# A change to a kernel

A Trainium2 kernel in Tile. Each change is traced through the code before it is run; then its result is given, and at the end why.

## The inputs

From the reference program:

~~~python
D_MODEL = 1024
BATCH = 1
SEQ = 512
DEPTH = 1
HEAD_DIM = 64
ATTN_HEADS = 8
DILATION_GROUPS = ((128, 1), (512, 4), (2048, 16))
N_GROUPS = len(DILATION_GROUPS)
ATTN_WIDTH = ATTN_HEADS * HEAD_DIM
QKV_WIDTH = N_GROUPS * ATTN_WIDTH
BLOCK = 128
ROPE_THETA = 10000.0
NEG_INF = -1e30
SSM_GROUP = 16
SSM_GROUPS = 32
SSM_WIDTH = SSM_GROUP * SSM_GROUPS
SSM_STATE = 64
DT_MIN = 1e-3
DT_MAX = 1e-1
N_BRANCH = 2
IN_WIDTH = 3 * QKV_WIDTH + SSM_WIDTH + N_BRANCH * D_MODEL
D_FF = -(-(8 * D_MODEL) // (3 * 256)) * 256
DN_ALPHA = (2.0 * DEPTH) ** 0.25
DN_BETA = (8.0 * DEPTH) ** -0.25
LN_EPS = 1e-5
kernel_name = "dilated_attn_s5_gated_hybrid_deepnorm"
~~~

The reference program's inputs, by name, type and shape:

~~~text
x: float32 [1, 512, 1024]
w_in: float32 [1, 1024, 7168]
b_gate: float32 [1, 2, 1024]
w_attn_br: float32 [1, 512, 1024]
w_ssm_br: float32 [1, 512, 1024]
w_out: float32 [1, 1024, 1024]
ssm_a_re: float32 [1, 32, 64]
ssm_a_im: float32 [1, 32, 64]
ssm_log_dt: float32 [1, 32]
ssm_b_re: float32 [1, 32, 64, 16]
ssm_b_im: float32 [1, 32, 64, 16]
ssm_c_re: float32 [1, 32, 16, 64]
ssm_c_im: float32 [1, 32, 16, 64]
ssm_d: float32 [1, 512]
w_glu: float32 [1, 512, 1024]
ln1_g: float32 [1, 1024]
ln1_b: float32 [1, 1024]
w_ff_gate: float32 [1, 1024, 2816]
w_ff_up: float32 [1, 1024, 2816]
w_ff_down: float32 [1, 2816, 1024]
ln2_g: float32 [1, 1024]
ln2_b: float32 [1, 1024]
~~~

## The kernel

This version passes the check below. Parts that the changes do not touch are left out, as marked.

~~~python
import math
from collections import deque
from contextlib import ExitStack
import numpy as np
import concourse.bass as bass
import concourse.tile as tile
from concourse import mybir
F32 = mybir.dt.float32
F32R = mybir.dt.float32r
I32 = mybir.dt.int32
AF = mybir.ActivationFunctionType
ALU = mybir.AluOpType
P = 128
S = 512
D = 1024
KT = D // P
NTT = S // P
DFF = 2816
NFF = DFF // P
NH = 8
NPAIR = 4
NG = 32
NGP = 16
ALPHA = 2.0 ** 0.25
EPS = 1e-5
RND = 12582912.0
NEG = -1e30
STEPS = [("u", 0, un, c) for un in range(2) for c in range(2)]
# ... lines 29 to 33 left out
N_GLU = len(STEPS)
N_BR = N_GLU + 4
N_OUT = N_BR + 8
N_FF = N_OUT + 8
N_DOWN = N_FF + 2 * NFF
NLAST = 4
A0, A1 = 17, 35
class Later:
    def __init__(self, eng):
        self.eng, self.ops = eng, deque()
    def __getattr__(self, name):
        fn = getattr(self.eng, name)
        return lambda *a, **k: self.ops.append((fn, a, k))
    def take(self, n):
        while n > 0 and self.ops:
            fn, a, k = self.ops.popleft()
            fn(*a, **k)
            n -= 1
    def take_from(self, other, n):
        for _ in range(n):
            self.ops.append(other.ops.popleft())
    def interleave(self, *others):
        sizes = [len(o.ops) for o in others]
        while any(o.ops for o in others):
            o = max(((len(o.ops) / max(s, 1), -j) for j, (o, s) in enumerate(zip(others, sizes))))
            self.ops.append(others[-o[1]].ops.popleft())
class Weights:
    def __init__(self, nc, pool, split):
        self.nc, self.split_to = nc, split
        self.units, self.raw, self.views = [], {}, {}
        self.free = deque((pool, n) for n in range(3))
        self.held = deque()
        self.pool = pool
        self.n_dma = self.n_split = 0
    def add(self, src, k, slot=None):
        self.units.append((src, k, slot))
    def load(self):
        m = self.n_dma
        if m == len(self.units):
            return
        self.n_dma += 1
        self.raw[m] = self.pool.tile([P, 2048], F32, tag="wraw", name=f"raw{m}", bufs=2)
        self.nc.sync.dma_start(self.raw[m], self.units[m][0])
    def take_slot(self, n):
        pool, j = self.free.popleft()
        self.held.append((pool, j))
        hi = pool.tile([P, 1024], F32R, tag=f"whi{j}", name=f"whi{j}_{n}", bufs=1)
        lo = pool.tile([P, 1024], F32R, tag=f"wlo{j}", name=f"wlo{j}_{n}", bufs=1)
        return hi, lo
    def put(self, n, hi, lo):
        k = self.units[n // 2][1]
        self.views[n] = tuple(z.rearrange("p (k c) -> p k c", k=k) for z in (hi, lo))
    def split(self):
        n = self.n_split
        if n == 2 * len(self.units):
            return
        self.n_split += 1
        m, u = divmod(n, 2)
        slot = self.units[m][2]
        if slot is None:
            hi, lo = self.take_slot(n)
        else:
            z = slot(f"w{n}", F32R)
            hi, lo = z[:, 0:1024], z[:, 1024:2048]
        self.split_to(hi, lo, self.raw[m][:, 1024 * u : 1024 * (u + 1)])
        self.put(n, hi, lo)
        if u == 1:
            del self.raw[m]
            self.load()
    def release(self):
        self.free.append(self.held.popleft())
        self.split()
def emit(ctx, tc, i, out):
    nc = tc.nc
    pe, dve, act, pool, sp = nc.tensor, nc.vector, nc.scalar, nc.gpsimd, nc.sync
    cp = ctx.enter_context(tc.tile_pool(name="cp", bufs=1))
    wp = ctx.enter_context(tc.tile_pool(name="wp", bufs=1))
    ap_ = ctx.enter_context(tc.tile_pool(name="ap_", bufs=4))
    ps = ctx.enter_context(tc.tile_pool(name="ps", bufs=1, space=bass.MemoryType.PSUM))
    dr = ctx.enter_context(tc.tile_pool(name="dr", bufs=1, space=bass.MemoryType.DRAM))
    def bank(n, name):
        return ps.tile([P, 512], F32, tag=f"b{n}", name=name)
    def ring(*ns):
        state = [0]
        def nxt(name):
            state[0] += 1
            return bank(ns[(state[0] - 1) % len(ns)], name)
        return nxt
    dense, scores, turned, outs = ring(0, 1, 2), ring(3, 4), ring(5, 6), ring(7)
    def split(hi, lo, src, scale=None):
        if scale is None:
            act.copy(hi, src)
            dve.tensor_tensor(lo, src, hi.bitcast(F32), op=ALU.subtract)
        else:
            act.mul(hi, src, scale)
            dve.scalar_tensor_tensor(lo, src, scale, hi.bitcast(F32), op0=ALU.mult, op1=ALU.subtract)
    def mm3(dst, a, b, first, last):
        pe.matmul(dst, a[0], b[0], start=first, stop=False)
        pe.matmul(dst, a[0], b[1], start=False, stop=False)
        pe.matmul(dst, a[1], b[0], start=False, stop=last)
    def act_pair(name):
        hi = [ap_.tile([P, 4, 512], F32R, tag="act", name=f"{name}_hi{j}") for j in range(2)]
        lo = [ap_.tile([P, 4, 512], F32R, tag="act", name=f"{name}_lo{j}") for j in range(2)]
        return hi, lo
    def kslice(pair, k, cols=slice(None)):
        return pair[0][k // 4][:, k % 4, cols], pair[1][k // 4][:, k % 4, cols]
    pa_ctx = ExitStack()
    pa = pa_ctx.enter_context(tc.tile_pool(name="pa", bufs=1))
    at = pa_ctx.enter_context(tc.tile_pool(name="at", bufs=2))
    def big(n, name, dt=F32):
        return pa.tile([P, 2048], dt, tag=f"big{n}", name=name)
    def gat(n, name, dt=F32):
        return pa.tile([P, 2048], dt, tag=f"gat{n}", name=name)
    w = Weights(nc, wp, split)
    w.add(None, 8)
    for n in range(2, N_GLU, 2):
        kind, g, un, _ = STEPS[n]
        if kind == "u":
# ... lines 152 to 155 left out
            w.add(i["w_in"][2 + 6 * g + 2 * "kqv".index(kind) + un], 4 if kind == "v" else 8)
    for un in range(2):
        w.add(i["w_glu"][un], 4)
    for un in range(4):
        w.add(i["w_br"][un], 4)
    for un in range(2):
        w.add(i["w_out"][un], 2)
    for un in range(2, 4):
        w.add(i["w_out"][un], 2, lambda name, dt: ffslot(name, dt))
    for f in range(NFF):
        w.add(i["w_gu"][f], 8)
    for f in range(NFF // 2):
        w.add(i["w_dn"][f], 1)
    warm = at.tile([P, 512], F32, tag="tv", name="warm")
    pool.memset(warm, 0.0)
    wb_ = dense("warm_b")
    wact = at.tile([P, 1], F32, tag="wact", name="wact", bufs=1)
    act.activation(wact, warm[:, 0:1], AF.Exp)
    for _ in range(4):
        pe.matmul(wb_, warm[:, 0:P], warm, start=True, stop=True)
    ident = cp.tile([P, P], F32, name="ident")
    xr = [big(4 + j, f"x_raw{j}") for j in range(2)]
    xp = act_pair("x")
    small = pa.tile([P, 3, NGP], F32, name="small")
    wu0 = big(0, "wu0_raw").rearrange("p (e k c) -> p e k c", e=2, k=8)
    wu0_src = i["w_in"][0].rearrange("p (e k c) -> p e k c", e=2, k=8)
    sp.dma_start(xr[0][:, 0:1024], i["xT"][:, 0:1024])
    act.dma_start(wu0[:, :, 0:4], wu0_src[:, :, 0:4])
    sp.dma_start(small, i["ssm_small"])
    sp.dma_start(xr[0][:, 1024:2048], i["xT"][:, 1024:2048])
    act.dma_start(wu0[:, :, 4:8], wu0_src[:, :, 4:8])
    sp.dma_start(xr[1][:, 0:1024], i["xT"][:, 2048:3072])
    sp.dma_start(xr[1][:, 1024:2048], i["xT"][:, 3072:4096])
    w.n_dma = 1
    w.n_split = 2
    w.load()
    rope = pa.tile([P, 2, 512], F32, name="rope")
    masks = pa.tile([P, 2, 256], F32, name="masks")
    bgate = pa.tile([P, 16], F32, name="bgate")
# ... lines 195 to 197 left out
    dmat = pa.tile([P, 8, 16], F32, name="dmat")
    sp.dma_start(sm, i["ssm_bc"])
    w.load()
    sp.dma_start(dmat, i["dmat"])
    sp.dma_start(bgate, i["bgate"])
    sp.dma_start(ident, i["ident"])
    sp.dma_start(rope, i["rope"])
    sp.dma_start(masks, i["masks"])
    late = Later(dve)
    t16s = big(8, "t16s").rearrange("p (n g) -> p n g", g=NGP)
    n16 = iter(range(128))
    def t16():
        return t16s[:, next(n16), :]
    def ts(o, a, s1, op0, s2=None, op1=None, eng=dve):
        if s2 is None:
            eng.tensor_scalar(o, a, s1, None, op0=op0)
        else:
            eng.tensor_scalar(o, a, s1, s2, op0=op0, op1=op1)
    def stt(o, a, s1, b, op0, op1, eng=dve):
        eng.scalar_tensor_tensor(o, a, s1, b, op0=op0, op1=op1)
    def tt(o, a, b, op, eng=dve):
        eng.tensor_tensor(o, a, b, op=op)
    def nearest(o, a, scale, eng):
        ts(o, a, scale, ALU.mult, eng=eng)
        ts(o, o, RND, ALU.add, eng=eng)
        ts(o, o, RND, ALU.subtract, eng=eng)
    def exp16(o, a, eng):
        w0, w1, w2, w3, w4, w5 = (t16() for _ in range(6))
        wi = t16().bitcast(I32)
        wj = t16().bitcast(I32)
        ts(w0, a, -160.0, ALU.max, 140.0, ALU.min, eng=eng)
        nearest(w1, w0, 1.4426950408889634, eng)
        stt(w2, w1, -0.693359375, w0, ALU.mult, ALU.add, eng=eng)
        ts(w4, w1, 0.5, ALU.mult, eng=eng)
        stt(w2, w1, 2.12194440e-4, w2, ALU.mult, ALU.add, eng=eng)
        ts(w4, w4, RND, ALU.add, eng=eng)
        ts(w3, w2, 1.9875691500e-4, ALU.mult, eng=eng)
        ts(w4, w4, RND, ALU.subtract, eng=eng)
        stt(w3, w3, 1.3981999507e-3, w2, ALU.add, ALU.mult, eng=eng)
        tt(w5, w1, w4, ALU.subtract, eng=eng)
        stt(w3, w3, 8.3334519073e-3, w2, ALU.add, ALU.mult, eng=eng)
        ts(wi, w4, 127.0, ALU.add, 8388608.0, ALU.mult, eng=eng)
        stt(w3, w3, 4.1665795894e-2, w2, ALU.add, ALU.mult, eng=eng)
        ts(wj, w5, 127.0, ALU.add, 8388608.0, ALU.mult, eng=eng)
        stt(w3, w3, 1.6666665459e-1, w2, ALU.add, ALU.mult, eng=eng)
        stt(w3, w3, 5.0000001201e-1, w2, ALU.add, ALU.mult, eng=eng)
        tt(w3, w3, w2, ALU.mult, eng=eng)
        stt(w3, w3, 1.0, w2, ALU.add, ALU.add, eng=eng)
        tt(w3, w3, wi.bitcast(F32), ALU.mult, eng=eng)
        tt(o, w3, wj.bitcast(F32), ALU.mult, eng=eng)
    def sincos16(a, parts):
        n, y, y2, s, c, q0, q1, q2, p0, p1 = (t16() for _ in range(10))
        r0, r1 = Later(dve), Later(dve)
        nearest(n, a, 0.6366197723675814, r0)
        stt(y, n, -1.5703125, a, ALU.mult, ALU.add, eng=r0)
# ... lines 253 to 255 left out
        tt(y2, y, y, ALU.mult, eng=r0)
        ts(s, y2, -1.9515295891e-4, ALU.mult, eng=r0)
        ts(c, y2, 2.443315711809948e-5, ALU.mult, eng=r0)
        stt(s, s, 8.3321608736e-3, y2, ALU.add, ALU.mult, eng=r0)
        stt(c, c, -1.388731625493765e-3, y2, ALU.add, ALU.mult, eng=r0)
        stt(s, s, -1.6666654611e-1, y2, ALU.add, ALU.mult, eng=r0)
        stt(c, c, 4.166664568298827e-2, y2, ALU.add, ALU.mult, eng=r0)
        tt(s, s, y, ALU.mult, eng=r0)
        stt(c, c, -0.5, y2, ALU.add, ALU.mult, eng=r0)
        tt(s, s, y, ALU.add, eng=r0)
        ts(c, c, 1.0, ALU.add, eng=r0)
        for _ in range(3):
            r1.ops.append(r0.ops.popleft())
        ts(q1, n, -0.5, ALU.add, eng=r1)
        nearest(q1, q1, 0.5, r1)
        stt(q2, q1, -2.0, n, ALU.mult, ALU.add, eng=r1)
        ts(q0, q1, -0.5, ALU.add, eng=r1)
        nearest(q0, q0, 0.5, r1)
        stt(q1, q0, -2.0, q1, ALU.mult, ALU.add, eng=r1)
        ts(q0, q2, -1.0, ALU.mult, 1.0, ALU.add, eng=r1)
        ts(q1, q1, -2.0, ALU.mult, 1.0, ALU.add, eng=r1)
        late.take_from(r1, 3)
        late.interleave(r0, r1, *parts)
        so, co = t16(), t16()
        tt(so, q0, s, ALU.mult, eng=late)
        tt(co, q0, c, ALU.mult, eng=late)
        tt(p0, q2, c, ALU.mult, eng=late)
        tt(p1, q2, s, ALU.mult, eng=late)
        tt(so, so, p0, ALU.add, eng=late)
        tt(co, co, p1, ALU.subtract, eng=late)
        tt(so, so, q1, ALU.mult, eng=late)
        tt(co, co, q1, ALU.mult, eng=late)
        return so, co
    def cmul(eng, dst_r, dst_i, ar, ai, br, bi, t0, t1):
        eng.tensor_tensor(dst_r, ar, br, op=ALU.mult)
        eng.tensor_tensor(t0, ai, bi, op=ALU.mult)
        eng.tensor_tensor(dst_i, ar, bi, op=ALU.mult)
        eng.tensor_tensor(t1, ai, br, op=ALU.mult)
        eng.tensor_tensor(dst_r, dst_r, t0, op=ALU.subtract)
        eng.tensor_tensor(dst_i, dst_i, t1, op=ALU.add)
    def bc(a, n):
        return a.unsqueeze(2).broadcast_to([P, NGP, n])
    ptmp = pa.tile([P, 2, NGP, 4], F32, name="ptmp")
    def powers(t, eng):
        for n0 in (1, 2, 4):
            lim = min(t.shape[3], 2 * n0 + 1)
            s, m = slice(n0 + 1, lim), lim - n0 - 1
            cmul(eng, t[:, 0, :, s], t[:, 1, :, s], t[:, 0, :, 1 : m + 1], t[:, 1, :, 1 : m + 1],
                 bc(t[:, 0, :, n0], m), bc(t[:, 1, :, n0], m), ptmp[:, 0, :, :m], ptmp[:, 1, :, :m])
    are, aim, ldt = (small[:, j, :] for j in range(3))
    dtt, er, cr, ci, den, w0, w1, w2, w3, w4 = (t16() for _ in range(10))
    pw = pa.tile([P, 2, NGP, 9], F32, name="pw")
    a8 = pa.tile([P, 2, NGP, 8], F32, name="a8")
    a64 = pa.tile([P, 2, NGP], F32, name="a64")
    neg = pa.tile([P, 2, NGP], F32, name="neg")
    pwn = pa.tile([P, NGP, 8], F32, name="pwn")
    a8n, a64n = neg[:, 0], neg[:, 1]
    ar1, ai1 = pw[:, 0, :, 1], pw[:, 1, :, 1]
    la, lb = Later(dve), Later(dve)
    exp16(dtt, ldt, la)
    tt(den, are, are, ALU.mult, eng=lb)
    tt(w0, aim, aim, ALU.mult, eng=lb)
    for z in (pw, a8):
        lb.memset(z[:, 0, :, 0], 1.0)
        lb.memset(z[:, 1, :, 0], 0.0)
    tt(den, den, w0, ALU.add, eng=lb)
    ts(bgate, bgate, 0.5, ALU.mult, eng=lb)
    lb.reciprocal(den, den)
    late.interleave(la, lb)
    tt(er, are, dtt, ALU.mult, eng=late)
    tt(dtt, aim, dtt, ALU.mult, eng=late)
    exp16(er, er, la)
    so, co = sincos16(dtt, [la])
    tt(ar1, er, co, ALU.mult, eng=late)
    tt(ai1, er, so, ALU.mult, eng=late)
    ts(w1, ar1, -1.0, ALU.add, eng=la)
    tt(w2, ai1, aim, ALU.mult, eng=la)
    tt(ci, ai1, are, ALU.mult, eng=la)
    tt(cr, w1, are, ALU.mult, eng=la)
    tt(w3, w1, aim, ALU.mult, eng=la)
    tt(cr, cr, w2, ALU.add, eng=la)
    tt(ci, ci, w3, ALU.subtract, eng=la)
    tt(cr, cr, den, ALU.mult, eng=la)
    tt(ci, ci, den, ALU.mult, eng=la)
    powers(pw, lb)
    bb = pa.tile([P, 2, NGP, 16], F32, name="bb")
    btmp = [zt[:, 256 * j : 256 * (j + 1)].rearrange("p (g h) -> p g h", g=NGP) for j in range(2)]
    b_raw = sm[:, 0].rearrange("p r (g h) -> p r g h", h=16)
    c_raw = sm[:, 1].rearrange("p r (g h) -> p r g h", h=16)
    cmul(la, bb[:, 0], bb[:, 1], bc(cr, 16), bc(ci, 16), b_raw[:, 0], b_raw[:, 1], *btmp)
    late.interleave(la, lb)
    ts(pwn, pw[:, 1, :, 0:8], -1.0, ALU.mult, eng=late)
    n_powers = len(late.ops)
    def step_powers():
        late.tensor_copy(a8[:, :, :, 1], pw[:, :, :, 8])
        powers(a8, late)
        cmul(late, a64[:, 0], a64[:, 1], a8[:, 0, :, 7], a8[:, 1, :, 7], a8[:, 0, :, 1], a8[:, 1, :, 1],
             ptmp[:, 0, :, 0], ptmp[:, 1, :, 0])
        ts(a8n, a8[:, 1, :, 1], -1.0, ALU.mult, eng=late)
        ts(a64n, a64[:, 1], -1.0, ALU.mult, eng=late)
    w.put(0, *w.take_slot(0))
    w.put(1, *w.take_slot(1))
    for q in range(4):
        for k in (2 * q, 2 * q + 1):
            split(xp[0][k // 4][:, k % 4, :], xp[1][k // 4][:, k % 4, :], xr[k // 4][:, 512 * (k % 4) : 512 * (k % 4) + 512])
            if q < 2:
                e, ks = k % 2, slice(4 * q, 4 * q + 4)
                split(w.views[e][0][:, ks], w.views[e][1][:, ks], wu0[:, e, ks])
            late.take(3)
    zds = [at.tile([P, 512], F32, tag="tv", name=f"zd{j}") for j in range(2)]
    def outer(eng, dst, a, b, bn, gh):
        nq = 1 if eng is pool else 2
        n = 8 // nq
        for q in range(nq):
# ... lines 370 to 372 left out
            z = (zt if nq == 1 else zds[q]).rearrange("p (g j h) -> p g j h", g=n, j=8)
            ar, ai = (a[:, r, gs].unsqueeze(2).broadcast_to(sh) for r in range(2))
            br, bi = (b[:, r, gs, 0:8].unsqueeze(3).broadcast_to(sh) for r in range(2))
            dre, dim = dst[:, ds, 0], dst[:, ds, 1]
            eng.tensor_tensor(dre, ar, br, op=ALU.mult)
            eng.tensor_tensor(z, ai, bi, op=ALU.mult)
            eng.tensor_tensor(dre, dre, z, op=ALU.subtract)
            if bn is not None:
                bm = bn[:, gs, 0:8].unsqueeze(3).broadcast_to(sh)
                eng.tensor_tensor(dim, ar, bm, op=ALU.mult)
            else:
# ... lines 384 to 386 left out
    def by_group(t):
        return t.rearrange("p (g r j h) -> p g r j h", g=8, r=2, j=8)
# ... lines 389 to 393 left out
    def pool_half():
        outer(pool, zss[0], bb, pw[:, :, :, 1:9], None, 0)
        outer(pool, cat[0], c_raw, pw, pwn, 0)
    def turn_b():
        for r in range(2):
            for par in range(2):
                sp.dma_start(bb2[64 * r : 64 * r + 64, par], bb[64 * par : 64 * par + 64, r])
    def turn_c(gh):
        ca[gh] = gat(1 + gh, f"cas{gh}").rearrange("p (a g e) -> p a g e", a=2, g=8)
        tf = cat[gh].rearrange("p g r j h -> p r g (j h)")
        for r in range(2):
            for par in range(2):
                sp.dma_start(ca[gh][64 * r : 64 * r + 64, par], tf[64 * par : 64 * par + 64, r])
    def make_pm(gh):
        pmT[gh] = big((0, 7)[gh], f"pmT{gh}").rearrange("p (g r m) -> p g r m", g=8, r=2)
        zf = zss[gh].rearrange("p g r j h -> p (g r) (j h)")
        pf = pmT[gh].rearrange("p g r m -> p (g r m)")
        for q in range(4):
            b = scores(f"pt{gh}{q}")
            for e in range(4):
                pe.transpose(b[:, 128 * e : 128 * e + 128], zf[:, 4 * q + e, :], ident)
            act.copy(pf[:, 512 * q : 512 * (q + 1)], b)
    kdr = dr.tile([NG, 16, 240], F32, name="kdr")
    tm = [None, None]
    def make_k():
        zer = pa.tile([16, 1, 112], F32, name="zer")
        pool.memset(zer, 0.0)
        sp.dma_start(kdr.rearrange("g h e -> h g e")[:, :, 0:112], zer.broadcast_to([16, NG, 112]))
        ksb = big(1, "ksb")[:, 0:1024].rearrange("p (a e) -> p a e", a=8)
        for q2 in range(2):
            b = turned(f"kb{q2}")
            for gq in range(4 * q2, 4 * q2 + 4):
                for q in range(4):
                    g = 4 * gq + q
                    gp, par = g // 2, g % 2
                    pe.matmul(b[32 * q : 32 * q + 16, 128 * (gq % 4) : 128 * (gq % 4) + 128],
                              bb2[:, par, gp, :], ca[gp // 8][:, par, gp % 8, :],
                              start=True, stop=True, tile_position=(0, 32 * q))
            for q in range(4):
                rows = slice(32 * q, 32 * q + 16)
                act.copy(ksb[rows, 4 * q2 : 4 * q2 + 4, :], b[rows].rearrange("p (g e) -> p g e", g=4))
        for q in range(4):
            rows = slice(32 * q, 32 * q + 16)
            dve.tensor_tensor(ksb[rows, :, 0:16], ksb[rows, :, 0:16], dmat[rows], op=ALU.add)
            sp.dma_start(kdr.rearrange("(a q) h e -> q h a e", q=4)[q][:, :, 112:240], ksb[rows])
        for j in range(2):
            tm[j] = big((6, 0)[j], f"tm{j}").rearrange("p (g m) -> p g m", g=16)
        for j in range(8):
            for h in range(2):
                sp.dma_start(tm[h][16 * (7 - j) : 16 * (7 - j) + 16],
                             kdr.rearrange("g h e -> h g e")[:, 16 * h : 16 * h + 16, 16 * (7 - j) : 16 * (7 - j) + 128])
    def proj_tile(ws, name, mid=None):
        b = dense(name)
        for k in range(KT):
            if k == 4 and mid:
                mid()
            mm3(b, (ws[0][:, k, :], ws[1][:, k, :]), kslice(xp, k), k == 0, k == KT - 1)
        return b
    udr = dr.tile([512, 512], F32, name="udr")
    ydr = dr.tile([512, 512], F32, name="ydr")
    ssm = {}
    def u_evac(b, n):
        act.copy(ssm["usb"][:, n, :].rearrange("p (j c) -> p c j", j=8), b.rearrange("p (c j) -> p c j", j=8))
    def u_first():
        ssm["usb"] = big(1, "usb").rearrange("p (q t) -> p q t", q=4)
        bs = [dense(f"pu0{e}") for e in range(2)]
        for q in range(4):
            for e in range(2):
                for k in (2 * q, 2 * q + 1):
                    mm3(bs[e], (w.views[e][0][:, k, :], w.views[e][1][:, k, :]), kslice(xp, k), k == 0, k == KT - 1)
        for e in range(2):
            u_evac(bs[e], e)
    def u_turn():
        sp.dma_start(udr.rearrange("(q p) t -> p q t", p=P), ssm["usb"])
        ssm["ut"] = big(2, "ut").rearrange("p (g c) -> p g c", g=NG)
        for j in range(8):
            sp.dma_start(ssm["ut"][16 * (7 - j) : 16 * (7 - j) + 16],
                         udr.rearrange("(g h) (j c) -> j h g c", h=16, j=8)[j])
    def state_inputs(r):
        ut = ssm["ut"]
        if r == 0:
            ssm["sst"] = big(8, "sst").rearrange("p (r g c) -> p r g c", r=2, g=NGP)
        for hf in range(2):
            b = (scores, turned)[r](f"sb{r}{hf}")
            for gp in range(8 * hf, 8 * hf + 8):
                for par in range(2):
                    pe.matmul(b[64 * par : 64 * par + 64, 64 * (gp % 8) : 64 * (gp % 8) + 64],
                              pmT[hf][:, gp % 8, r, 64 * par : 64 * par + 64], ut[:, 2 * gp + par, :],
                              start=True, stop=True)
            act.copy(ssm["sst"][:, r, 8 * hf : 8 * hf + 8, :], b.rearrange("p (g c) -> p g c", g=8))
    gx = pa.tile([P, 2, 8, NGP], F32, name="gx")
    e1 = pa.tile([P, 2, NGP], F32, name="e1")
    e2 = pa.tile([P, 2, NGP], F32, name="e2")
    def scan():
        sv = ssm["sst"].rearrange("p r g (b s) -> p r g b s", s=8)
        c1, c2 = (zt[:, 256 * j : 256 * (j + 1)].rearrange("p (r g b) -> p r g b", r=2, g=NGP) for j in range(2))
        sh4 = [P, 2, NGP, 8]
        m_r = a8[:, 0, :, 1].unsqueeze(1).unsqueeze(3).broadcast_to(sh4)
        m_i, m_n = (z.unsqueeze(2).broadcast_to(sh4[:1] + sh4[2:]) for z in (a8[:, 1, :, 1], a8n))
        for s in range(1, 8):
            last, cur = sv[:, :, :, :, s - 1], sv[:, :, :, :, s]
# ... lines 495 to 500 left out
        pool.tensor_copy(gx[:, :, 1, :], sv[:, :, :, 0, 7])
        q_r = a64[:, 0].unsqueeze(1).broadcast_to([P, 2, NGP])
        for b in range(1, 7):
            pool.tensor_tensor(e1, gx[:, :, b], q_r, op=ALU.mult)
# ... lines 505 to 509 left out
        hsh = [P, NGP, 8, 8]
        gr, gi = (gx[:, r].rearrange("p b g -> p g b").unsqueeze(3).broadcast_to(hsh) for r in range(2))
        qr, qi = (a8[:, r].unsqueeze(2).broadcast_to(hsh) for r in range(2))
        cmul(late, hst[:, 0], hst[:, 1], gr, gi, qr, qi,
             *(z.rearrange("p (g b s) -> p g b s", g=NGP, b=8) for z in (zt, prep[:, 0:1024])))
        for r in range(2):
            late.tensor_tensor(hst[:, r, :, :, 1:8], hst[:, r, :, :, 1:8], sv[:, r, :, :, 0:7], op=ALU.add)
        ssm["hst"] = hst
    def turn_s():
        late.take(100)
        h2 = big(8, "h2").rearrange("p (a g c) -> p a g c", a=2, g=NGP)
        hf = ssm["hst"].rearrange("p r g b s -> p r g (b s)")
        for r in range(2):
            for par in range(2):
                sp.dma_start(h2[64 * r : 64 * r + 64, par], hf[64 * par : 64 * par + 64, r])
        ssm["h2"] = h2
    def ssm_out(q):
        if q == 0:
            ssm["ysb"] = gat(0, "ysb").rearrange("p (g c) -> p g c", g=NG)
        ysb, ut, h2 = ssm["ysb"], ssm["ut"], ssm["h2"]
        b = turned(f"yb{q}")
        for gl in range(8):
            g = 8 * q + gl
            gp, par = g // 2, g % 2
            d = b[:, 64 * gl : 64 * gl + 64]
            pe.matmul(d, tm[g // 16][:, g % 16, :], ut[:, g, :], start=True, stop=False)
            pe.matmul(d, ca[gp // 8][:, par, gp % 8, :], h2[:, par, gp, :], start=False, stop=True)
        y2 = at.tile([P, 512], F32, tag="sw", name=f"y2_{q}")
# ... lines 538 to 541 left out
        stt(ysb[:, 8 * q : 8 * q + 8, :].rearrange("p g c -> p (g c)"), y2, 1.0, b, ALU.add, ALU.mult)
    def turn_y():
        yv = ydr.rearrange("(g h) (i c) -> i h g c", h=16, i=8)
        for j in range(8):
            sp.dma_start(yv[j], ssm["ysb"][16 * j : 16 * j + 16])
        ssm["ych"] = gat(3, "ych")
        sp.dma_start(ssm["ych"].rearrange("p (q t) -> p q t", q=4), ydr.rearrange("(q p) t -> p q t", p=P))
    st = [pa.tile([P, 2, 4, NH], F32, name=f"st{j}") for j in range(2)]
    oa = [None, None]
    def qk_tile(dv, ws, g, hp, name, mid):
        b = proj_tile(ws, f"p{name}{hp}", mid)
        sw = at.tile([P, 512], F32, tag="sw", name=f"sw{name}{hp}")
        cq = at.tile([P, 512], F32, tag="cq", name=f"cq{name}{hp}")
        dve.stream_shuffle(sw, b, list(range(16, 32)) + list(range(16)))
        tt(cq, b, rope[:, 0, :], ALU.mult)
        (dve if g < 2 else pool).tensor_tensor(sw, sw, rope[:, 1, :], op=ALU.mult)
        if g == 0:
            tt(dv[:, hp, :], cq, sw, ALU.add)
        else:
            tt(dv[:, hp, :].rearrange("p (r n) -> p n r", r=4), cq.rearrange("p (n r) -> p n r", r=4),
               sw.rearrange("p (n r) -> p n r", r=4), ALU.add)
# ... lines 563 to 578 left out
    def attn_keys(kind, blk):
        if kind == 0:
            return [(qkv[0], kb) for kb in range(max(blk - 1, 0), blk + 1)]
        return [(qkv[1], blk), (qkv[2], blk)]
    def attn_scores(kind, h, b2):
        hp, hh = h // 2, h % 2
# ... lines 585 to 605 left out
        for blk, ks, n, so, mk in pts:
            sx = at.tile([P, 256], F32, tag="sx", name=f"sx{kind}{h}{blk}")
            pt = at.tile([P, 256], F32, tag="pt", name=f"pt{kind}{h}{blk}")
            mneg, zsum = st[kind][:, 0, blk, h : h + 1], st[kind][:, 1, blk, h : h + 1]
            dve.tensor_tensor_reduce(sx[:, :n], so, mk, -0.125, 3e38, ALU.add, ALU.min, mneg)
            act.activation(pt[:, :n], sx[:, :n], AF.Exp, bias=mneg, scale=-1.0, accum_out=zsum)
            res.append((blk, ks, n, pt))
        units[kind, h, b2] = res
    def attn_turn(kind, h, b2):
# ... lines 615 to 620 left out
        tv = at.tile([P, 512], F32, tag="tv", name=f"tv{kind}{h}{b2}")
        if pts[0][2] == 256:
            act.copy(tv, tb)
        else:
            act.copy(tv[:, 0:128], tb[:, 0:128])
            act.copy(tv[:, 256:512], tb[:, 256:512])
        units[kind, h, b2] = pts, tv
    def attn_values(kind, h, b2):
        hp, hh = h // 2, h % 2
        pts, tv = units.pop((kind, h, b2))
        if hh == 0 and b2 == 0:
            units["o", kind] = outs(f"o{kind}{hp}")
        ob = units["o", kind]
        for e, (blk, ks, n, _) in enumerate(pts):
            for c, (z, kb) in enumerate(ks):
                o = 256 * e + 128 * c
                pe.matmul(ob[64 * hh : 64 * hh + 64, 128 * blk : 128 * blk + 128],
                          z[2][:, kb, 64 * h : 64 * h + 64], tv[:, o : o + 128],
                          start=(c == 0), stop=(c == len(ks) - 1))
        if hh == 1 and b2 == 1:
            if hp == 0:
                oa[kind] = big((8, 3)[kind], f"oa{kind}").rearrange("p (q t) -> p q t", q=4)
            act.copy(oa[kind][:, hp, :], ob)
    merged = {}
    def merge_stats():
        sel = at.tile([8, NPAIR, P], F32, tag="sw", name="sel")
        sp.dma_start(sel, i["sel"])
        stt_ = big(0, "sts")
        sts = [[stt_[0:8, 512 * (2 * k + e) : 512 * (2 * k + e + 1)] for e in range(2)] for k in range(2)]
        for kind in range(2):
            for e in range(2):
# ... lines 652 to 654 left out
                if kind == 0:
                    dve.tensor_copy(sts[kind][e], b[0:8])
                else:
                    dve.tensor_copy(sts[kind][e].rearrange("p (n r) -> p r n", r=4),
                                    b[0:8].rearrange("p (r n) -> p r n", r=4))
        mg = at.tile([8, 512], F32, tag="sw", name="mg")
        zg = at.tile([8, 512], F32, tag="cq", name="zg")
        tt(mg, sts[0][0], sts[1][0], ALU.min)
        for kind in range(2):
            tt(sts[kind][0], mg, sts[kind][0], ALU.subtract)
            act.activation(sts[kind][0], sts[kind][0], AF.Exp)
            tt(sts[kind][1], sts[kind][0], sts[kind][1], ALU.mult)
        tt(zg, sts[0][1], sts[1][1], ALU.add)
        dve.reciprocal(zg, zg)
        selr = at.tile([8, NPAIR, P], F32R, tag="tv", name="selr")
        dve.tensor_copy(selr, sel)
        hl = big(2, "whl", F32R)
        whl = [[hl[0:8, 512 * (2 * k + e) : 512 * (2 * k + e + 1)] for e in range(2)] for k in range(2)]
        for kind in range(2):
            tt(sts[kind][0], sts[kind][0], zg, ALU.mult)
            split(whl[kind][0], whl[kind][1], sts[kind][0])
        merged.update(sel=selr, w=whl)
        for j, n in ((5, "h"), (6, "l")):
            merged[n] = big(j, f"at{n}", F32R).rearrange("p (q t) -> p q t", q=4)
    def merge_pair(hp):
        wb = [turned(f"wb{hp}{k}") for k in range(2)]
        for kind in range(2):
            for e in range(2):
                pe.matmul(wb[kind], merged["sel"][:, hp, :], merged["w"][kind][e], start=(e == 0), stop=(e == 1))
        tt(oa[0][:, hp, :], oa[0][:, hp, :], wb[0], ALU.mult)
        a1 = at.tile([P, 512], F32, tag="cq", name=f"a1{hp}")
        tt(a1.rearrange("p (n r) -> p n r", r=4), oa[1][:, hp, :].rearrange("p (r n) -> p n r", r=4),
           wb[1].rearrange("p (n r) -> p n r", r=4), ALU.mult)
        tt(a1, a1, oa[0][:, hp, :], ALU.add)
        split(merged["h"][:, hp, :], merged["l"][:, hp, :], a1)
    gts = [None] * 4
    def gate_tile(ws, un, c, mid):
        ch = 2 * un + c
        if ch % 4 == 0:
            gts[ch // 4] = gat((1, 2, 0, 3)[ch // 4], f"gt{ch // 4}").rearrange("p (q t) -> p q t", q=4)
        b = proj_tile(ws, f"pg{ch}", mid)
        act.activation(gts[ch // 4][:, ch % 4, :], b, AF.Tanh, bias=bgate[:, ch : ch + 1], scale=0.5)
    gluin = {}
    def split_y():
        yh, yl = (big(j, f"y{n}", F32R) for j, n in ((4, "h"), (1, "l")))
        split(yh, yl, ssm["ych"], 0.5)
        gluin["y"] = [z.rearrange("p (q t) -> p q t", q=4) for z in (yh, yl)]
    qkv = [None] * 3
    fill = {}
    def at_step(n, fn, *a):
        fill.setdefault(n, []).append((fn, a))
    def run_fill(n):
        for fn, a in fill.pop(n, ()):
            fn(*a)
    def at_dve():
        outer(late, zss[1], bb, pw[:, :, :, 1:9], None, 1)
        outer(late, cat[1], c_raw, pw, pwn, 1)
        step_powers()
    for n in range(5, 18):
        at_step(0.5 * n, late.take, 4)
    at_step(3.5, u_turn)
    at_step(4, turn_b)
    at_step(5.5, make_pm, 0)
    at_step(6, make_pm, 1)
    at_step(7, state_inputs, 0)
    at_step(7.5, state_inputs, 1)
    at_step(8, turn_c, 0)
    at_step(8, turn_c, 1)
    at_step(8.5, scan)
    at_step(10.5, make_k)
    for n in range(28, 31):
        at_step(0.5 * n, late.take, 3)
    at_step(15, turn_s)
    for q in range(4):
        at_step(17.5 + 0.5 * q, ssm_out, q)
    at_step(19.5, turn_y)
    order = [(2 * hp + hh, b2) for hp in range(NPAIR) for b2 in range(2) for hh in range(2)]
    for kind, first in ((0, A0), (1, A1)):
        for j, o in enumerate(order):
            at_step(first + j + 2, attn_values, kind, *o)
            at_step(first + j + 1, attn_turn, kind, *o)
            at_step(first + j, attn_scores, kind, *o)
    at_step(51.5, split_y)
    at_step(53, merge_stats)
    for hp in range(NPAIR):
        at_step(N_GLU - 1 + hp + 0.5, merge_pair, hp)
    late.take(20)
    w.split()
    u_first()
    late.take(25)
    w.release()
    w.release()
    late.take(200)
    pool_half()
    at_dve()
    for n in range(2, N_GLU):
        kind, g, un, c = STEPS[n]
        def mid(n=n):
            run_fill(n)
        if kind == "u":
            u_evac(proj_tile(w.views[n], f"pu{un}{c}", mid), 2 * un + c)
        elif kind == "g":
            gate_tile(w.views[n], un, c, mid)
        else:
            if un == 0 and c == 0:
                dv = big({"k": (4, 1, 0), "q": (5, 2, 5), "v": (3, 7, 6)}[kind][g], f"{kind}{g}")
                if qkv[g] is None:
# ... lines 762 to 767 left out
                qk_tile(dv, w.views[n], g, 2 * un + c, f"{kind}{g}", mid)
        if kind != "v":
            w.release()
        elif c == 1:
            w.release()
            w.release()
        run_fill(n + 0.5)
    gh_, gl_ = (big(j, f"g{n}", F32R).rearrange("p (q t) -> p q t", q=4) for j, n in ((7, "h"), (0, "l")))
    glu = ring(0, 1, 2, 3)
    for n in range(4):
        ws = w.views[N_GLU + n]
        bs = []
        for e in range(2):
            b = glu(f"gl{n}{e}")
            co = slice(128 * e, 128 * e + 128)
            for k in range(4):
                mm3(b, (ws[0][:, k, co], ws[1][:, k, co]), (gluin["y"][0][:, k, :], gluin["y"][1][:, k, :]), k == 0, k == 3)
            bs.append(b)
        th = at.tile([P, 512], F32, tag="sw", name=f"th{n}")
        act.activation(th, bs[1], AF.Tanh, scale=0.5)
        stt(th, th, 1.0, bs[0], ALU.add, ALU.mult)
        split(gh_[:, n, :], gl_[:, n, :], th, 0.5)
        w.release()
        run_fill(N_GLU + n + 0.5)
    mx = act_pair("mix")
    for u in range(4):
        bank0 = (4, 0)[u % 2]
        bb_ = [[bank(bank0 + 2 * e + c, f"b{'as'[e]}{2 * u + c}") for c in range(2)] for e in range(2)]
        for e in range(2):
            ws = w.views[N_BR + 2 * u + e]
            src = ((merged["h"], merged["l"]), (gh_, gl_))[e]
            for c in range(2):
                co = slice(128 * c, 128 * c + 128)
                for k in range(4):
                    mm3(bb_[e][c], (ws[0][:, k, co], ws[1][:, k, co]), (src[0][:, k, :], src[1][:, k, :]), k == 0, k == 3)
            if e == 0:
                w.release()
        for c in range(2):
            ch = 2 * u + c
            t0, t1 = gts[ch // 4][:, ch % 4, :], gts[2 + ch // 4][:, ch % 4, :]
            m2 = at.tile([P, 512], F32, tag="sw", name=f"m2{ch}")
            m1 = at.tile([P, 512], F32, tag="cq", name=f"m1{ch}")
            stt(m1, t0, 1.0, bb_[0][c], ALU.add, ALU.mult)
            stt(m2.rearrange("p (c i) -> p c i", i=8), t1.rearrange("p (c i) -> p c i", i=8), 1.0,
                bb_[1][c].rearrange("p (i c) -> p c i", i=8), ALU.add, ALU.mult)
            (dve if u == 3 else pool).tensor_tensor(m1, m1, m2, op=ALU.add)
            hi, lo = kslice(mx, ch)
            split(hi, lo, m1, 0.5)
        w.release()
    pa_ctx.close()
    pb = ctx.enter_context(tc.tile_pool(name="pb", bufs=1))
    bt = ctx.enter_context(tc.tile_pool(name="bt", bufs=2))
    w.free.extend((pb, n) for n in range(3, 5))
    def ffslot(name, dt=F32):
        return pb.tile([P, 2048], dt, tag="ff", name=name, bufs=11)
    xn = [ffslot(f"xn{j}").rearrange("p (t d) -> p t d", t=2) for j in range(2)]
    lnb = ffslot("lnb").rearrange("p (e d) -> p e d", e=2)
    for j in range(2):
        act.dma_start(xn[j], i["x"].rearrange("(t p) d -> p t d", p=P)[:, 2 * j : 2 * j + 2, :])
    act.dma_start(lnb, i["ln1"].unsqueeze(0).broadcast_to([P, 2, D]))
    hn = pb.tile([P, NTT, D], F32, name="hn")
    epsb = pb.tile([P, 1], F32, name="epsb")
    pool.memset(epsb, -0.5)
    def rstd(mv):
        ts(mv[:, 2:3], mv[:, 1:2], EPS, ALU.add)
        pool.tensor_tensor(mv[:, 3:4], mv[:, 2:3], epsb, op=ALU.pow)
    def normalize(z, mv, ln, shared, done=None):
        if shared:
            nm = bt.tile([P, 1], F32, tag="nm", name="nm")
            stt(nm, mv[:, 0:1], -1.0, mv[:, 3:4], ALU.mult, ALU.mult)
        for e in (1, 0) if shared else (0, 1):
            cs = slice(512 * e, 512 * e + 512)
            if shared and e == 1:
                act.activation(z[:, cs], z[:, cs], AF.Identity, bias=nm, scale=mv[:, 3:4])
                pool.tensor_tensor(z[:, cs], z[:, cs], ln[:, 0, cs], op=ALU.mult)
                pool.tensor_tensor(z[:, cs], z[:, cs], ln[:, 1, cs], op=ALU.add)
            else:
                stt(z[:, cs], z[:, cs], mv[:, 0:1], ln[:, 0, cs], ALU.subtract, ALU.mult)
                stt(z[:, cs], z[:, cs], mv[:, 3:4], ln[:, 1, cs], ALU.mult, ALU.add)
                if done and not shared:
                    done(cs)
        if done and shared:
            done(slice(0, 512))
            done(slice(512, 1024))
    bst1 = [bt.tile([P, 2, 6], F32, name=f"bsta{t}", bufs=1) for t in range(NTT)]
    hp_ = tuple([ffslot(f"h{n}{j}", F32R).rearrange("p (k t) -> p k t", k=4) for j in range(2)] for n in "hl")
    def wo_mm(d, n, t):
        ws = w.views[N_OUT + n]
        for k in range(2):
            kk = 2 * (n % 4) + k
            mm3(d, kslice(mx, kk, slice(128 * t, 128 * t + 128)), (ws[0][:, k, :], ws[1][:, k, :]), kk == 0, kk == KT - 1)
    def wo_out(d, t, e):
        cs = slice(512 * e, 512 * e + 512)
        stt(hn[:, t, cs], xn[t // 2][:, t % 2, cs], ALPHA, d, ALU.mult, ALU.add)
        dve.bn_stats(bst1[t][:, e, :], hn[:, t, cs])
    hturn = ring(4, 5, 6, 7)
    def turn_h(t):
        z = hn[:, t, :]
        tsl = slice(128 * t, 128 * t + 128)
        for j in range(2):
            b = hturn(f"hb{t}{j}")
            for e in range(4):
                k = 4 * j + e
                pe.transpose(b[:, 128 * e : 128 * e + 128], z[:, 128 * k : 128 * k + 128], ident)
            split(hp_[0][j][:, :, tsl], hp_[1][j][:, :, tsl], b.rearrange("p (e c) -> p e c", e=4))
    od = [bank(4 + t, f"wo0{t}") for t in range(NTT)]
    for n in range(4):
        for t in range(NTT):
            wo_mm(od[t], n, t)
        if n < 3:
            w.release()
            if n < 2:
                w.split()
    for t in range(NTT):
        wo_out(od[t], t, 0)
    od = [bank(t, f"wo1{t}") for t in range(NTT)]
    w.release()
    for t in range(NTT):
        for n in range(4, 8):
            wo_mm(od[t], n, t)
            if t == 3 and n == 5:
                turn_h(1)
        if t == 2:
            turn_h(0)
        wo_out(od[t], t, 1)
        mv = bt.tile([P, 4], F32, tag="mv", name=f"mva{t}")
        dve.bn_aggr(mv[:, 0:2], bst1[t])
        rstd(mv)
        normalize(hn[:, t, :], mv, lnb, t < 3)
        if t < 3:
            w.split()
    ffs = []
    fb = {}
    def ff_mm(f, e, cs):
        if (f, e) not in fb:
            fb[f, e] = bank((2 * f + e) % 8, f"fg{f}{e}")
        ws = w.views[N_FF + 2 * f + e]
        for k in range(KT):
            mm3(fb[f, e][:, cs], (ws[0][:, k, :], ws[1][:, k, :]), kslice(hp_, k, cs), k == 0, k == KT - 1)
    def ff_gate(f):
        if f % 2 == 0:
            if f < 14:
                slot = ffslot(f"ff{f // 2}", F32R)
                ffs.append(slot.rearrange("p (e c t) -> p e c t", e=2, c=2))
            else:
                slot = ap_.tile([P, 4, 512], F32R, tag="act", name=f"ff{f // 2}")
                ffs.append(slot.rearrange("p (e c) t -> p e c t", e=2))
        cur = ffs[-1]
        th = bt.tile([P, 512], F32, tag="fth", name=f"fth{f}")
        act.activation(th, fb[f, 0], AF.Tanh, scale=0.5)
        stt(th, th, 1.0, fb[f, 0], ALU.add, ALU.mult)
        tt(th, th, fb[f, 1], ALU.mult)
        split(cur[:, 0, f % 2, :], cur[:, 1, f % 2, :], th, 0.5)
    for n in range(4):
        ff_mm(n // 2, n % 2, slice(0, 256))
        if n in (0, 2):
            turn_h(2 + n // 2)
    for n in range(4):
        ff_mm(n // 2, n % 2, slice(256, 512))
# ... lines 927 to 934 left out
    lnb2 = ffslot("lnb2").rearrange("p (e d) -> p e d", e=2)
    act.dma_start(lnb2, i["ln2"].unsqueeze(0).broadcast_to([P, 2, D]))
    acc = [[bank((4 + 2 * t + e) % 8, f"dn{t}{e}") for e in range(2)] for t in range(NTT)]
    def down(k, t, cs):
        f, c = k // 2, k % 2
        ws = w.views[N_DOWN + k]
        e, o = cs.start // 512, cs.start % 512
        mm3(acc[t][e][:, o : o + cs.stop - cs.start],
            (ffs[f][:, 0, c, 128 * t : 128 * t + 128], ffs[f][:, 1, c, 128 * t : 128 * t + 128]),
            (ws[0][:, 0, cs], ws[1][:, 0, cs]), k == 0, k == NFF - 1)
    for k in range(NFF - NLAST):
        for t in range(NTT):
            for e in range(2):
                down(k, t, slice(512 * e, 512 * e + 512))
        w.release()
    for t in range(NTT):
        z = hn[:, t, :]
        last = t == NTT - 1
        bst = bt.tile([P, 3, 6], F32, tag="bst", name=f"bstb{t}")
        mv = bt.tile([P, 4], F32, tag="mv", name=f"mvb{t}")
        for e in range(2):
# ... lines 956 to 958 left out
            stt(z[:, cs], z[:, cs], ALPHA, acc[t][e], ALU.mult, ALU.add)
            dve.bn_stats(bst[:, e, :], z[:, cs])
        dve.bn_aggr(mv[:, 0:2], bst[:, 0:2])
        rstd(mv)
        normalize(z, mv, lnb2, not last,
                  lambda cs: sp.dma_start(out[128 * t : 128 * t + 128, cs], z[:, cs]))
def constants():
    f32 = np.float32
# ... lines 967 to 981 left out
    sel = np.zeros((8, NPAIR, P), f32)
    for hp in range(NPAIR):
        for m in range(P):
            sel[2 * hp + m // 64, hp, m] = 1.0
    return {"rope": rope, "masks": masks, "sel": sel, "ident": np.eye(P, dtype=f32)}
def layout(a):
# ... lines 988 to 997 left out
    def units(m, nk, cols):
        k, c = m.shape
        t = m.reshape(k // (nk * P), nk, P, c // cols, cols).transpose(0, 3, 2, 1, 4)
        return np.ascontiguousarray(t.reshape(-1, P, nk * cols))
    def pairs(m, nk, cols):
        k, c = m.shape
        t = m.reshape(nk, P, c // (2 * cols), 2, cols).transpose(2, 1, 3, 0, 4)
        return t.reshape(-1, P, 2 * nk * cols)
# ... lines 1006 to 1008 left out
    def state(m):
        return m.reshape(NGP, 2, 64, *m.shape[2:]).transpose(1, 2, 0, *range(3, m.ndim + 1)).reshape(P, NGP, *m.shape[2:])
    are, aim = state(a["ssm_a_re"][0]), state(a["ssm_a_im"][0])
# ... lines 1012 to 1028 left out
def build(inputs):
    import concourse.bacc as bacc
    a = {k: np.asarray(v) for k, v in inputs.items()}
    arrays = {f"in_{k}": np.ascontiguousarray(v) for k, v in {**layout(a), **constants()}.items()}
    nc = bacc.Bacc("TRN2", target_bir_lowering=False, num_devices=1)
    aps = {k[3:]: nc.dram_tensor(k, v.shape, mybir.dt.from_np(v.dtype), kind="ExternalInput").ap()
           for k, v in arrays.items()}
    out = nc.dram_tensor("out_dram", (S, D), F32, kind="ExternalOutput").ap()
    with tile.TileContext(nc) as tc:
        with ExitStack() as ctx:
            with tc.manual_schedule():
                emit(ctx, tc, aps, out)
    return nc, arrays
def kernel(**inputs):
    from concourse.bass_utils import run_bass_kernel_spmd
    nc, arrays = build(inputs)
    r = run_bass_kernel_spmd(nc, [arrays], core_ids=[0])
    return np.asarray(r.results[0]["out_dram"]).reshape(1, S, D)
~~~

## The check

Each version is built for the chip and then run in the instruction-level simulator with its race detector on. The run must end, and the outputs must be finite and agree with the reference within bounds. A version can fail by a data race, a semaphore race, a deadlock, NaN or inf, wrong values, a read of memory that it has not written, or a refusal by the build. The simulator fills memory that was never written with NaN and refuses most reads of bytes that still belong to an earlier tile. Tile gives a tile its slot at its first write; tiles of one tag take their slots in the order in which the code first writes them, while other ready work may be reordered; a deadlock over slots is found when the kernel is built.

## Change 1, to the kernel above

~~~diff
--- before.py
+++ after.py
@@ -171,7 +171,7 @@
     wb_ = dense("warm_b")
     wact = at.tile([P, 1], F32, tag="wact", name="wact", bufs=1)
     act.activation(wact, warm[:, 0:1], AF.Exp)
-    for _ in range(4):
+    for _ in range(3):
         pe.matmul(wb_, warm[:, 0:P], warm, start=True, stop=True)
     ident = cp.tile([P, P], F32, name="ident")
     xr = [big(4 + j, f"x_raw{j}") for j in range(2)]
@@ -319,7 +319,6 @@
         lb.memset(z[:, 0, :, 0], 1.0)
         lb.memset(z[:, 1, :, 0], 0.0)
     tt(den, den, w0, ALU.add, eng=lb)
-    ts(bgate, bgate, 0.5, ALU.mult, eng=lb)
     lb.reciprocal(den, den)
     late.interleave(la, lb)
     tt(er, are, dtt, ALU.mult, eng=late)
@@ -347,6 +346,7 @@
     ts(pwn, pw[:, 1, :, 0:8], -1.0, ALU.mult, eng=late)
     n_powers = len(late.ops)
     def step_powers():
+        ts(bgate, bgate, 0.5, ALU.mult, eng=late)
         late.tensor_copy(a8[:, :, :, 1], pw[:, :, :, 8])
         powers(a8, late)
         cmul(late, a64[:, 0], a64[:, 1], a8[:, 0, :, 7], a8[:, 1, :, 7], a8[:, 0, :, 1], a8[:, 1, :, 1],
@@ -415,10 +415,10 @@
             act.copy(pf[:, 512 * q : 512 * (q + 1)], b)
     kdr = dr.tile([NG, 16, 240], F32, name="kdr")
     tm = [None, None]
+    zer = pa.tile([16, 1, 112], F32, name="zer")
+    pool.memset(zer, 0.0)
+    act.dma_start(kdr.rearrange("g h e -> h g e")[:, :, 0:112], zer.broadcast_to([16, NG, 112]))
     def make_k():
-        zer = pa.tile([16, 1, 112], F32, name="zer")
-        pool.memset(zer, 0.0)
-        sp.dma_start(kdr.rearrange("g h e -> h g e")[:, :, 0:112], zer.broadcast_to([16, NG, 112]))
         ksb = big(1, "ksb")[:, 0:1024].rearrange("p (a e) -> p a e", a=8)
         for q2 in range(2):
             b = turned(f"kb{q2}")
@@ -714,30 +714,30 @@
         at_step(0.5 * n, late.take, 4)
     at_step(3.5, u_turn)
     at_step(4, turn_b)
-    at_step(5.5, make_pm, 0)
-    at_step(6, make_pm, 1)
-    at_step(7, state_inputs, 0)
-    at_step(7.5, state_inputs, 1)
-    at_step(8, turn_c, 0)
-    at_step(8, turn_c, 1)
-    at_step(8.5, scan)
-    at_step(10.5, make_k)
-    for n in range(28, 31):
+    at_step(7, make_pm, 0)
+    at_step(7, make_pm, 1)
+    at_step(8, state_inputs, 0)
+    at_step(8.5, state_inputs, 1)
+    at_step(9, turn_c, 0)
+    at_step(9, turn_c, 1)
+    at_step(9.5, scan)
+    at_step(11.5, make_k)
+    for n in range(30, 33):
         at_step(0.5 * n, late.take, 3)
-    at_step(15, turn_s)
+    at_step(16.5, turn_s)
     for q in range(4):
-        at_step(17.5 + 0.5 * q, ssm_out, q)
-    at_step(19.5, turn_y)
+        at_step(18.5 + 0.5 * q, ssm_out, q)
+    at_step(20.5, turn_y)
     order = [(2 * hp + hh, b2) for hp in range(NPAIR) for b2 in range(2) for hh in range(2)]
     for kind, first in ((0, A0), (1, A1)):
         for j, o in enumerate(order):
             at_step(first + j + 2, attn_values, kind, *o)
             at_step(first + j + 1, attn_turn, kind, *o)
             at_step(first + j, attn_scores, kind, *o)
-    at_step(51.5, split_y)
-    at_step(53, merge_stats)
+    at_step(51.5, merge_stats)
+    at_step(53, split_y)
     for hp in range(NPAIR):
-        at_step(N_GLU - 1 + hp + 0.5, merge_pair, hp)
+        at_step(N_GLU - 1.5 + hp, merge_pair, hp)
     late.take(20)
     w.split()
     u_first()
@@ -783,6 +783,7 @@
             for k in range(4):
                 mm3(b, (ws[0][:, k, co], ws[1][:, k, co]), (gluin["y"][0][:, k, :], gluin["y"][1][:, k, :]), k == 0, k == 3)
             bs.append(b)
+        run_fill(N_GLU + n)
         th = at.tile([P, 512], F32, tag="sw", name=f"th{n}")
         act.activation(th, bs[1], AF.Tanh, scale=0.5)
         stt(th, th, 1.0, bs[0], ALU.add, ALU.mult)
@@ -822,9 +823,6 @@
         return pb.tile([P, 2048], dt, tag="ff", name=name, bufs=11)
     xn = [ffslot(f"xn{j}").rearrange("p (t d) -> p t d", t=2) for j in range(2)]
     lnb = ffslot("lnb").rearrange("p (e d) -> p e d", e=2)
-    for j in range(2):
-        act.dma_start(xn[j], i["x"].rearrange("(t p) d -> p t d", p=P)[:, 2 * j : 2 * j + 2, :])
-    act.dma_start(lnb, i["ln1"].unsqueeze(0).broadcast_to([P, 2, D]))
     hn = pb.tile([P, NTT, D], F32, name="hn")
     epsb = pb.tile([P, 1], F32, name="epsb")
     pool.memset(epsb, -0.5)
@@ -878,24 +876,30 @@
             w.release()
             if n < 2:
                 w.split()
+            if n == 1:
+                for j in range(2):
+                    sp.dma_start(xn[j], i["x"].rearrange("(t p) d -> p t d", p=P)[:, 2 * j : 2 * j + 2, :])
+                sp.dma_start(lnb, i["ln1"].unsqueeze(0).broadcast_to([P, 2, D]))
     for t in range(NTT):
         wo_out(od[t], t, 0)
     od = [bank(t, f"wo1{t}") for t in range(NTT)]
     w.release()
+    mvs = [bt.tile([P, 4], F32, name=f"mva{t}", bufs=1) for t in range(NTT)]
     for t in range(NTT):
         for n in range(4, 8):
             wo_mm(od[t], n, t)
-            if t == 3 and n == 5:
-                turn_h(1)
+            if t == 2 and n == 5:
+                turn_h(0)
+        wo_out(od[t], t, 1)
+        dve.bn_aggr(mvs[t][:, 0:2], bst1[t])
+        rstd(mvs[t])
         if t == 2:
-            turn_h(0)
-        wo_out(od[t], t, 1)
-        mv = bt.tile([P, 4], F32, tag="mv", name=f"mva{t}")
-        dve.bn_aggr(mv[:, 0:2], bst1[t])
-        rstd(mv)
-        normalize(hn[:, t, :], mv, lnb, t < 3)
-        if t < 3:
-            w.split()
+            continue
+        if t == 3:
+            turn_h(1)
+            normalize(hn[:, 2, :], mvs[2], lnb, True)
+        normalize(hn[:, t, :], mvs[t], lnb, t < 3)
+        w.split()
     ffs = []
     fb = {}
     def ff_mm(f, e, cs):
~~~

### Trace

1. Hunks in diff order.
- Warm matmuls into `wb_` (dense bank 0): 4 becomes 3.
- The `bgate` halving moves from `lb` to the head of `step_powers`, on `late`.
- `zer`, its memset and the DMA into `kdr[..., 0:112]` move out of `make_k`; the DMA goes from SP to ACT.
- Fill steps move: `make_pm` to 7, `state_inputs` to 8/8.5, `turn_c` to 9, `scan` to 9.5, `make_k` to 11.5, takes of 3 to 15/15.5/16, `turn_s` to 16.5, `ssm_out` to 18.5..20, `turn_y` to 20.5.
- `merge_stats` goes 53 to 51.5, `split_y` 51.5 to 53, and `merge_pair` half-steps start one earlier.
- `run_fill(N_GLU + n)` is added.
- The `xn` and `lnb` DMAs move to SP at `n == 1` of the first wo loop.
- Normalize reorder: `mvs` tiles, `turn_h(0)` inside t=2, `normalize` of t=2 postponed into t=3.

2. Warm-up. Each matmul has `start=True, stop=True` and `wb_` feeds no printed reader. One fewer changes no value. Closed.

3. `bgate`. Does the halving reach the engine before a gate reads it? The late queue filled by `at_dve` holds two outers and `step_powers`. With nq=2 and six operations per q (partly left out; the other branch is assumed to match), the outers give 24. `step_powers` gives 1 + 1 + 18 (three cmuls of 6) + 6 + 2 = 28. The sum is 52. The takes at 2.5, 3, ..., 8.5 are 13 x 4 = 52. All are issued by 8.5, ahead of `scan` at 9.5 and well ahead of any gate. The added operation exactly fills the last take. Closed on that count.

4. `zer` on ACT. The memset on Pool writes it and Tile orders the DMA after it. The columns 0:112 of `kdr` are disjoint from 112:240, and the `tm` reads come in `make_k` afterwards, with Tile's dependencies. ACT may issue a plain HWDGE copy. Closed.

5. SSM steps. `zss[1]` needs the first 12 late operations, issued by 3.5; `make_pm` is at 7. `pmT` (big 0 and 7) is read at 8 and 8.5, before `tm1` takes big 0 at 11.5. `ksb` in big 1 follows `usb`, read by `u_turn` at 3.5. `sst` in big 8 is followed by `h2` at 16.5, after the additions to `hst`, which the takes of 3 have issued by 16. `oa[0]` takes big 8 with its first write at 17+3+2 = 22, after the last `ssm_out` at 20. The tags of `hst` and `cat` are left out.

6. Step numbering. How many steps exist, and which step is which? The middle of STEPS is left out. `IN_WIDTH` = 3*1536 + 512 + 2048 = 7168 = 56 x 128, so N_GLU = 56: four u, 36 k/q/v, 16 gate steps (ch = 0..15, four `gts` of four). The printed placements indicate the order: v0 must be ready for values at A0+2 = 19. Kind 1 begins scores at 35 and values at 37, which needs q2 by 35 and v2 by about 37. `q2` takes big 5 from `q0`, whose last scores are at 17+15 = 32, so `q2` cannot be written before step 32. With the groups in order, group 0 is 4..15, group 1 is 16..27 and group 2 is 28..39. All these bounds hold. The gates then are 40..55, and ch = n - 40.

7. Does the moved `ssm_out(3)` at 20 meet `q1` (big 2, `ut`'s tag), first written in step 20? `run_fill(20)` runs in `proj_tile` at k == 4, before `tt(dv[:, hp, :], ...)`. The read of `ut` is emitted first. Closed.

8. `merge_stats` at 51.5. Kind 1 scores end at 35+15 = 50, turns at 51, values at 52. The statistics are complete at 50. `sts` takes big 0 (k2) and `whl` big 2 (q1), last read by scores at 50. `merged["h"]`, `merged["l"]` are big 5 and big 6, and `v2` in big 6 is still read at 52. Does that block? The slot is given at first write, which is the split in `merge_pair(0)` at 54.5. Closed. `selr` with tag `tv` (two slots) takes tv of j=14, whose values ran at 51; tv of j=15 keeps the other slot until 52. Closed too.

9. `merge_pair` at 54.5, 55.5, 56.5, 57.5. `oa[1]`'s last copy is at 52. The loop calls `run_fill(n + 0.5)` to 55.5, and the GLU loop calls 56.5 and 57.5, so all four run. The added `run_fill(56 + n)` pops nothing.

10. `split_y` at 53. Its outputs big 4 (k0) and big 1 (k1) are free. Its source is `ssm["ych"] = gat(3, "ych")`. Who else uses gat 3? `gat((1, 2, 0, 3)[ch // 4], ...)` gives gat 3 to `gt3` at ch = 12. That is step 40+12 = 52. The tile's first write is `act.activation(gts[3][:, 0, :], b, AF.Tanh, ...)`, emitted after step 52's projection. Tag `gat3` lives in `pa`, with bufs=1.
In the old order `split_y` at 51.5 was emitted just ahead of step 52. In the new order:
 - step 52: ACT activation, first write of `gt3`, needs the slot of `ych`;
 - step 53, at k == 4: `act.mul(hi, ychs, 0.5)` and `dve.scalar_tensor_tensor(lo, ...)` read `ych`.
The release of `ych` depends on all its accessors, the two reads at 53 among them. The first write of `gt3` waits for that release, while the `act.mul` stands behind it on the same ACT queue. ScalarE's queue is strict FIFO by the Trainium skill's PSUM page. The emit runs under `tc.manual_schedule()`, so the later read cannot pass. The cycle is closed: `gt3` waits for `split_y`, which waits behind `gt3`. Under `tc.manual_schedule()` even a free choice of how the engines interleave would leave the ACT pair in this order.

11. Could the gates stand in another order and avoid this? It would need ch 12 at step 53 or later (at 53 the mid fill would precede the write). Sixteen gate steps ending at 55 put ch 12 at 52, and step 6's bounds leave little room for another arrangement. The left-out lines keep a small doubt.

12. `xn`/`lnb`. The ff tag has 11 slots: xn 2, lnb 1, four late w_out splits, `hp_` 4, which is 11 together. The changed first-write order therefore needs no early release. `wo_out`, which reads `xn`, comes after the DMAs. Closed.

13. Normalize. `mvs` are four tiles with bufs=1, named individually as `bst1` is. t=2 is aggregated and then normalized in t=3 before `turn_h(2)` in the ff loop. `turn_h(0)` at t=2 follows normalize of t=0, and `turn_h(1)` at t=3 follows t=1. Splits occur at t = 0, 1, 3: three, as before. Closed.

14. Weighing. The one fault is the tag `gat3` cycle between the first write of `gt3` at 52 and `split_y`'s read of `ych` at 53. It is met while the build assigns slots, ahead of any simulation, and holds on every schedule given the deduced step order. The forecast is a deadlock found by the build.

Verdict before the run: it deadlocks (chance of passing: 5 in 100).

### Result

The version deadlocked.

~~~text
DeadlockException: Deadlock detected!
Tile raw29_3624 (needed by I-3625, InstDMACopy from kernel.py::76) is waiting for a slot of tag 'wraw' of pool 'wp' (bufs=2); all of that tag's slots are held by raw27_3385, raw28_3496.
Tile gt3_3588 (needed by I-3619, InstActivation from kernel.py::696) is waiting for a slot of tag 'gat3' of pool 'pa' (bufs=1); all of that tag's slots are held by ych_1693.
If the tiles on a line above must be live at the same time, raise bufs= for their tag or give some of them another tag.
  line 1048, in kernel: nc, arrays = build(inputs)
  line 1041, in build: with tile.TileContext(nc) as tc:
~~~

## Trying a fix

Step 10 found this: `gt3_3588`, needed by I-3619, waits for tag `gat3`, held by `ych_1693`; `raw29_3624` is likely stuck downstream. The line `at_step(53, split_y)` is at fault. `split_y` must precede step 52's activation, so it returns to 51.5, behind the moved `merge_stats`.

~~~diff
--- before.py
+++ after.py
@@ -736,5 +736,5 @@
             at_step(first + j, attn_scores, kind, *o)
     at_step(51.5, merge_stats)
-    at_step(53, split_y)
+    at_step(51.5, split_y)
     for hp in range(NPAIR):
         at_step(N_GLU - 1.5 + hp, merge_pair, hp)
~~~

Both reads of `ych` are now emitted before the first write of `gt3`, so `gat3` can be released. Its outputs take big 4 and big 1, whose keys are last read by scores at step 50 or earlier. `merge_stats` stays at 51.5; it uses big 0 and big 2, so the two do not compete for a slot. The remaining risk is in the left-out lines and in the later reordering of the `w_out` loops, which the deadlock may have hidden. Chance of passing: 88 in 100.

The patched version passed the check.

The run confirms that `split_y` at 51.5 ends the deadlock over `gat3`; the patched version was not run on a chip. The patch gives up only the delay of `split_y`, and `merge_stats` keeps its new step. The other hunks passed together, and none was tested alone.

## Why change 1 failed

A tile gets its slot at its first write, and in a tag with one slot that write waits for every reader of the earlier tile. That the slot comes at the first write is given with the check. ScalarE's written order, kept by `tc.manual_schedule()`, then keeps the pending read behind the waiting write. Before the change, `at_step(51.5, split_y)` put that read before the write.

On a chip. The build stops while the instructions are being ordered, so no program exists and nothing reaches a chip.

The trace in hindsight. Step 10 decided it, with the right tag, tiles and instruction order. One quotation in it is false: "act.mul(hi, ychs, 0.5)". The code has `act.mul(hi, src, scale)` and is handed `ssm["ych"]` and 0.5; `ychs` does not exist.

The other numbers recount: 24 + 28 = 52 late operations against 13 x 4, scores, turns and values of kind 1 ending at 50, 51 and 52, and 2 + 1 + 4 + 4 = 11 `ff` slots.

Steps 6 and 11 inferred the step order, since the STEPS lines that set it are left out, and step 3 assumed the unseen branch of `outer`. The message bears out the conflict over which step 11 kept a doubt, and the `raw29` load fits the release after step 52, which splits view 55, the second half of `raw27`. The trace did not foresee the `wraw` line. The patched version passed, so steps 3 to 9, 12 and 13 met no fault in the check.

To carry over. When a scheduled helper moves later in a manually ordered kernel, list the tiles it reads and find, for each tag, the later first write that needs one of their slots. No read of the earlier tile may stand behind that write in one engine's order, or depend on it in another way.
